# A change to a kernel

A Trainium2 kernel in raw Bass. Each change is traced through the code before it is run; then its result is given, and at the end why.

## The inputs

From the reference program:

~~~python
D_MODEL = 1024
BATCH = 1
SEQ = 512
DEPTH = 1
EPS = 1e-6
N_SUB = 3
D_FF = 2816
CHUNK = 64
HG_HEADS = 4
HG_DK = 128
HG_DV = 128
HG_QK = HG_HEADS * HG_DK
HG_WIDTH = HG_HEADS * HG_DV
GLA_HEADS = 4
GLA_DK = 64
GLA_DV = 128
GLA_K = GLA_HEADS * GLA_DK
GLA_V = GLA_HEADS * GLA_DV
GLA_RANK = 16
GLA_NORMALIZER = 16.0
IN_SPLITS = (HG_QK, HG_QK, HG_WIDTH, HG_WIDTH,
             GLA_K, GLA_K, GLA_V, GLA_V, GLA_RANK,
             D_MODEL, D_MODEL)
IN_WIDTH = sum(IN_SPLITS)
IN_OFFSETS = tuple(int(o) for o in np.cumsum(IN_SPLITS)[:-1])
kernel_name = 'hybrid_hgrn2_gla_macaron_adaln'
_drawn_inputs = setup_inputs
def setup_inputs(seed: int = 0) -> dict:
    key = jax.random.key(seed)
    ks = jax.random.split(key, 20)
    D = D_MODEL
    def w(k, shape, fan_in, s=1.0):
        return jax.random.normal(k, shape, jnp.float32) * (s * fan_in ** -0.5)
    return {
        'x': jax.random.normal(ks[0], (BATCH, SEQ, D), jnp.float32),
        'c': jax.random.normal(ks[1], (BATCH, D), jnp.float32),
        'w_ada': w(ks[2], (DEPTH, D, N_SUB * 3 * D), D, 0.5),
        'b_ada': 0.02 * jax.random.normal(ks[3], (DEPTH, N_SUB * 3 * D), jnp.float32),
        'norm_gains': 1.0 + 0.02 * jax.random.normal(ks[4], (DEPTH, N_SUB, D), jnp.float32),
        'ffn1_w_in': w(ks[5], (DEPTH, D, 2 * D_FF), D),
        'ffn1_w_down': w(ks[6], (DEPTH, D_FF, D), D_FF),
        'w_in_mix': w(ks[7], (DEPTH, D, IN_WIDTH), D),
        'w_gk_up': w(ks[8], (DEPTH, GLA_RANK, GLA_K), GLA_RANK),
        'b_gk_up': 0.1 * jax.random.normal(ks[9], (DEPTH, GLA_K), jnp.float32),
        'lb_logits': 0.5 * jax.random.normal(ks[10], (DEPTH + 1, HG_QK), jnp.float32),
        'hg_norm': 1.0 + 0.02 * jax.random.normal(ks[11], (DEPTH, HG_DV), jnp.float32),
        'gla_norm': 1.0 + 0.02 * jax.random.normal(ks[12], (DEPTH, GLA_DV), jnp.float32),
        'w_up_hg': w(ks[13], (DEPTH, HG_WIDTH, D), HG_WIDTH),
        'w_up_gla': w(ks[14], (DEPTH, GLA_V, D), GLA_V),
        'w_out': w(ks[15], (DEPTH, D, D), D),
        'ffn2_w_in': w(ks[16], (DEPTH, D, 2 * D_FF), D),
        'ffn2_w_down': w(ks[17], (DEPTH, D_FF, D), D_FF),
        'final_norm': 1.0 + 0.02 * jax.random.normal(ks[18], (D,), jnp.float32),
    }
def setup_inputs(seed=0):
    import zlib
    import numpy as np
    out = dict(_drawn_inputs(seed))
    spreads = {}
    factors = {'b_ada': 3.137,
     'norm_gains': 8.0,
     'b_gk_up': 8.0,
     'lb_logits': 8.0,
     'hg_norm': 8.0,
     'gla_norm': 8.0,
     'final_norm': 2.906}
    for name, (base, spread) in spreads.items():
        noise = np.random.default_rng([zlib.crc32(name.encode()), seed]).standard_normal(out[name].shape)
        drawn = base * np.exp(spread * noise) if base else spread * noise
        out[name] = __import__('jax').numpy.asarray(drawn.astype(out[name].dtype))
    for name, factor in factors.items():
        out[name] = (out[name] * factor).astype(out[name].dtype)
    return out
~~~

## The kernel

This version passes the check below. Parts that the changes do not touch are left out, as marked.

~~~python
import concourse.bass as bass
from concourse import mybir
def trunk_program(nc, x, c, w_ada, b_ada, norm_gains, ffn1_w_in, ffn1_w_down, w_in_mix, w_gk_up, b_gk_up,
                  lb_logits, hg_norm, gla_norm, w_up_hg, w_up_gla, w_out, ffn2_w_in, ffn2_w_down,
                  final_norm, out):
    F32, F32R, BF16, I8 = mybir.dt.float32, mybir.dt.float32r, mybir.dt.bfloat16, mybir.dt.int8
    ACT, ALU = mybir.ActivationFunctionType, mybir.AluOpType
    ds = bass.ds
    P = 128
    T = x.shape[1]
    D = x.shape[2]
    DB = D // P
    TT = T // P
    FF = ffn1_w_down.shape[1]
    FB = FF // P
    CW = 256
    NP = FF // CW
    CHUNK = 64
    NC = T // CHUNK
    HEADS = 4
    EPS = 1e-6
    UNIT = DB * CW
    AW = 512
    LN_FLOOR = 2.0 ** -63
    xv = x[0]
    ada = w_ada[0]
    widths = (512, 512, 512, 512, 256, 256, 512, 512, 16, D, D)
    at = [sum(widths[:i]) for i in range(len(widths))]
    HQ, HF, HI, HG, GQ, GK, GV, GG, GLOW, RHG, RGLA = at
    N_F1IN = 0
    N_F1DOWN = N_F1IN + 2 * NP
    N_MIX = N_F1DOWN + 12
    MIX = [("hf", HF, 0), ("hq", HQ, 0), ("vh", HI, 0), ("gh", HG, 0), ("hf", HF, 1), ("hq", HQ, 1),
           ("vh", HI, 1), ("gh", HG, 1), ("low", GLOW, 0), ("gk", GK, 0), ("gq", GQ, 0), ("vg", GV, 0),
           ("gg", GG, 0), ("vg", GV, 1), ("gg", GG, 1)]
    N_END = N_MIX + len(MIX)
    N_OUT = N_END + 12
    N_F2IN = N_OUT + 4
    N_F2DOWN = N_F2IN + 2 * NP
    N_UNITS = N_F2DOWN + 12
# ... lines 41 to 43 left out
    RANK = 16
    from contextlib import ExitStack
    ctx = ExitStack()
    with ctx:
        def sb(name, shape, dt=F32):
            return ctx.enter_context(nc.sbuf_tensor(name, shape, dt))
        def sem(name):
            return ctx.enter_context(nc.semaphore(name))
        X = sb("X", [P, DB, T])
        RAW = [sb(f"RAW{s}", [P, UNIT]) for s in range(2)]
        WH = [sb(f"WH{s}", [P, UNIT], F32R) for s in range(2)]
        WL = [sb(f"WL{s}", [P, UNIT], F32R) for s in range(2)]
        S = sb("S", [P, T])
        PT = sb("PT", [P, 124])
        PST = sb("PST", [124, P])
        MOD = sb("MOD", [P, 9 * DB])
        AV = sb("AV", [P, 4, DB])
        GATE = sb("GATE", [P, 3, DB])
        COND = sb("COND", [P, DB])
        IDENT = sb("IDENT", [P, P])
        ONES = sb("ONES", [P, P])
        MASKF = sb("MASKF", [P, 64])
        MASK = sb("MASK", [P, 6, 64], I8)
        MASKD = sb("MASKD", [P, P], I8)
        RST = sb("RST", [P, T], BF16)
# ... lines 69 to 71 left out
        EPST = sb("EPST", [P, 1])
        LB = sb("LB", [P, HEADS])
        OML = sb("OML", [P, HEADS])
        LBD = sb("LBD", [P, HEADS])
        GT = sb("GT", [P, 2, NC])
        FT = sb("FT", [P, 2, NC])
        GKW = sb("GKW", [RANK, 256])
        H_BYTES = DB * T * 4
        ARENA = 106496
        arena = sb("arena", [P, (ARENA + 2 * H_BYTES) // 4])
        base = arena_offset(nc, arena)
        def place(name, shape, offset, dt=F32):
            return nc.alloc_sbuf_tensor_at(name, shape, dt, offset=base + offset)
        HO = ARENA
        HH = place("HH", [P, DB, T], HO, F32R)
        HL = place("HL", [P, DB, T], HO + H_BYTES, F32R)
        OUTT = place("OUTT", [P, TT, D], HO)
        UH = place("UH", [P, FB, T], 0, F32R)
        UL = place("UL", [P, FB, T], FB * T * 4, F32R)
        NT = 2 * FB * T * 4 - 8192
        TN = place("TN", [P, 2, T], NT)
        HFULL = place("HFULL", [P, 2, T], NT + 4096)
        SG = place("SG", [P, 2, T], 2 * FB * T * 4)
        RMS = place("RMS", [P, T], 2 * FB * T * 4)
        ADAW = [place(f"ADAW{s}", [P, 2, AW], 94208 + 4096 * s) for s in range(2)]
        YF = [place(f"YF{s}", [P, T], 94208 + 2048 * s) for s in range(2)]
        ACC = place("ACC", [P, AW], 102400)
        ADA0 = place("ADA0", [P, 4, DB, AW], 0)
        XST = place("XST", [P, TT, D], 65536)
        ACC0 = place("ACC0", [P, 4, AW], NT)
        QHG = place("QHG", [P, HEADS, T], 0)
        KHG = place("KHG", [P, HEADS, T], 8192)
        CHG = place("CHG", [P, HEADS, T], 16384)
        VHG = place("VHG", [P, TT, 512], 24576)
        QGL = place("QGL", [P, 2, T], 32768)
        KGL = place("KGL", [P, 2, T], 36864)
        CGL = place("CGL", [P, 2, T], 40960)
        VGL = place("VGL", [P, TT, 512], 45056)
        GO = place("GO", [P, 2 * HEADS, T], 53248)
        KP = place("KP", [P, 6, T], 69632)
        SC = place("SC", [P, TT * 640], 81920)
        QP = place("QP", [P, 6, T // 2], 92160)
        QU = place("QU", [P, T], 98304)
        KL = place("KL", [P, T], 100352)
        W256 = place("W256", [P, T], 102400)
        W512 = place("W512", [P, T], 104448)
        YH = [place("YHh", [P, HEADS, T], 8192, F32R), place("YHg", [P, HEADS, T], 0, F32R)]
        YL = [place("YLh", [P, HEADS, T], 16384, F32R), place("YLg", [P, HEADS, T], 24576, F32R)]
        MH = place("MH", [P, DB, T], 53248, F32R)
        ML = place("ML", [P, DB, T], 69632, F32R)
        RG = [place(f"RG{s}", [P, 2, T], 86016 + 4096 * s) for s in range(2)]
        PS = ctx.enter_context(nc.psum_tensor("PS", [P, 8, 512], F32))
        PC_C, PC_BADA, PC_GAIN, PC_FINAL, PC_HGN, PC_GLN, PC_BGK, PC_LB = 0, 8, 80, 104, 112, 113, 114, 116
        raw_in = [sem("raw_in0"), sem("raw_in1")]
        unit_hi = sem("unit_hi")
        unit_lo = sem("unit_lo")
        unit_done = sem("unit_done")
        small_in, x_in, ada0_in, gkw_in = sem("small_in"), sem("x_in"), [sem(f"ada0_in{j}") for j in range(8)], sem("gkw_in")
        ada_in = [sem(f"ada_in{s}") for s in range(2)]
        consts, constd = sem("consts"), sem("constd")
        small_t, small_ready, cond_ready, lb_ready = sem("small_t"), sem("small_ready"), sem("cond_ready"), sem("lb_ready")
        ada_acc, ada_red, mod_ready = sem("ada_acc"), sem("ada_red"), sem("mod_ready")
        xt_done, xready = sem("xt_done"), sem("xready")
        sq_ready, sacc = sem("sq_ready"), sem("sacc")
        ssq_done, v_ready, r_ready, x_ln, x_rms = sem("ssq_done"), sem("v_ready"), sem("r_ready"), sem("x_ln"), sem("x_rms")
        av_ready, t_ready, h_hi, h_lo = sem("av_ready"), sem("t_ready"), sem("h_hi"), sem("h_lo")
# ... lines 138 to 149 left out
        LEVELS = [64, 32, 16, 8, 4, 2]
        def slot(n):
            return n % 2
        def raw_count(n):
            return 16 * (n // 2 + 1)
        def blocks(ap, size):
            return ap.rearrange("p (n b) -> p n b", b=size)
        PREPS = [dict(q=QHG[:, h, :], k=KHG[:, h, :], c=CHG[:, h, :]) for h in range(HEADS)] + \
                [dict(q=QGL[:, g, :], k=KGL[:, g, :], c=CGL[:, g, :]) for g in range(2)]
        PREP_NEEDS = [2, 2, 6, 6, 11, 11]
        V_NEEDS = [3, 3, 7, 7, 12, 12, 14, 14]
        G_NEEDS = [4, 4, 8, 8, 13, 13, 15, 15]
        def prep_of(a):
            return a if a < HEADS else HEADS + (a - HEADS) // 2
        def rows_of(a):
            return slice(0, P) if a < HEADS else slice(64 * (a % 2), 64 * (a % 2) + 64)
        def before_prep(p):
            return {1: 0, 2: 1, 3: 2, 4: 3, 5: 5}[p]
        def norm_in(a):
            if a < HEADS:
                return CHG[:, a, :], KHG[:, a, :]
            return QHG[:, a - HEADS, :], VHG[:, a - HEADS, :]
        STAGES_AT = [(29, 30, 31, 33, 39), (41, 45, 46, 48, 51), (60, 61, 62, 65, 70), (77, 80, 83, 85, 88),
                     (95, 96, 97, 101, 109), (103, 104, 105, 111, 116), (114, 115, 117, 119, 126),
                     (120, 121, 122, 128, 131)]
        GK_AT = 79
        ORDER = ("E0 E1 a0 b0 E2 V0 A0 E3 a1 Q0 b1 T0 E4 U0 V1 A1 Q1 E5 T1 a2 U1 b2 E6 V2 A2 E7 Q2 a3 T2 b3 U2 E8 "
                 "V3 G0 G1 A3 E9 Q3 a4 T3 E10 b4 U3 V4 A4 E11 V5 A5 E12 Q4 a5 T4 b5 U4 Q5 E13 V6 T5 A6 U5 V7 A7 "
                 "E14 Q6 T6 U6 Q7 T7 U7").split()
        def mix_banks(j):
            return (2, 3) if j % 2 == 0 else (0, 1)
# ... lines 181 to 189 left out
        def _(sp):
            def load(n, nslot, dst_cols, src, wait=None):
                if wait is not None:
                    sp.wait_ge(unit_lo, wait)
                sp.dma_start(dst_cols, src).then_inc(raw_in[nslot], 16)
            def cols(w, col, kb0=0, nk=DB, width=CW):
                return w.rearrange("(k p) n -> p k n", p=P)[:, kb0:kb0 + nk, col] if not isinstance(col, int) \
                    else w.rearrange("(k p) n -> p k n", p=P)[:, kb0:kb0 + nk, col:col + width]
            def raw(n, nk=DB, width=CW):
                return RAW[slot(n)][:, 0:nk * width].rearrange("p (k c) -> p k c", c=width)
            for t in range(TT):
# ... lines 201 to 209 left out
            def load_ada(acc, col):
                for j in range(4):
                    sp.wait_ge(ada_acc, acc + 2 * j - 2)
                    sp.dma_start(ADAW[j % 2][:, :, :], ada_rows[:, 2 * j:2 * j + 2, col]).then_inc(ada_in[j % 2], 16)
# ... lines 214 to 217 left out
            def load_down(base_n, i, w, last=False):
                for q in range(2):
                    for piece, (kb0, nk) in enumerate(((0, 8), (8, 8), (16, FB - 16))):
                        n = base_n + 3 * q + piece
                        load(n, slot(n), raw(n, nk), cols(w, ds(2 * CW * i + q * CW, CW), kb0, nk), 6 * i + n - 1)
# ... lines 223 to 261 left out
        def raw_value(n, i_term=0):
            extra = 0
            for q in range(4):
                u = N_END + 3 * q + 2
                if u <= n and slot(u) == slot(n):
                    extra += 1
            return 16 * (n // 2 + 1 + extra) + i_term
# ... lines 269 to 273 left out
            def done(ins):
                cn[0] += 1
                ins.then_inc(consts, 1)
# ... lines 277 to 330 left out
        def _(pe):
            mm = nc.tensor.matmul
            def weights(n, width=CW):
                hi = WH[slot(n)][:, :].rearrange("p (k c) -> p k c", c=width)
                lo = WL[slot(n)][:, :].rearrange("p (k c) -> p k c", c=width)
                return hi, lo
            def three(ps, whi, wlo, ahi, alo, start, stop):
                mm(ps, whi, ahi, start=start, stop=False)
                mm(ps, whi, alo, start=False, stop=False)
                return mm(ps, wlo, ahi, start=False, stop=stop)
            def unit(n, value, banks, ahi, alo, kb0=0, nk=DB, first=True, last=True, wait_h=None,
                     width=CW, before=None):
                pe.wait_ge(unit_lo, value)
                whi, wlo = weights(n, width)
                for k in range(nk):
                    if before is not None:
                        before(k)
                    if wait_h is not None:
                        pe.wait_ge(h_lo, wait_h + k + 1)
                    for m in range(max(width // P, 1)):
                        w = slice(m * P, min((m + 1) * P, width))
                        rows = w.stop - w.start
                        ins = three(PS[0:rows, banks[m], :], whi[:, k, w], wlo[:, k, w], ahi[:, kb0 + k, :],
                                    alo[:, kb0 + k, :], first and k == 0, last and k == nk - 1)
                ins.then_inc(unit_done, 1)
            def unit_v(n, banks, before):
                pe.wait_ge(unit_lo, n + 1)
                whi, wlo = weights(n)
                for t in range(TT):
                    ps = PS[:, banks[t // 2], (t % 2) * CW:(t % 2 + 1) * CW]
                    tok = slice(t * P, (t + 1) * P)
                    for k in range(DB):
                        if k % 4 == 0:
                            before(2 * t + k // 4)
                        mm(ps, HH[:, k, tok], whi[:, k, :], start=k == 0, stop=False)
                        mm(ps, HL[:, k, tok], whi[:, k, :], start=False, stop=False)
                        ins = mm(ps, HH[:, k, tok], wlo[:, k, :], start=False, stop=k == DB - 1)
                ins.then_inc(unit_done, 1)
            def sum_squares(g):
                pe.wait_ge(sacc, 9 * g + 9)
                mm(PS[:, 7, :], ONES[:, :], S[:, :], start=True, stop=True).then_inc(ssq_done, 1)
            pe.wait_ge(consts, 7)
            pe.wait_ge(small_in, 16 * 8)
# ... lines 374 to 382 left out
            for piece in range(4):
                pe.wait_ge(ada_acc, DB * (piece + 1))
                for m in range(4):
                    ins = mm(PS[:, 6, 4 * piece + m:4 * piece + m + 1], ACC0[:, piece, m * P:(m + 1) * P],
                             ONES[:, 0:1], start=True, stop=True)
                ins.then_inc(ada_red, 1)
            def ada_reduce(acc, mod):
                pe.wait_ge(ada_acc, acc)
                pe.wait_ge(mod_ready, mod)
                for m in range(4):
                    ins = mm(PS[:, 6, m:m + 1], ACC[:, m * P:(m + 1) * P], ONES[:, 0:1], start=True, stop=True)
                ins.then_inc(ada_red, 1)
            def ada_reduce_at(at, acc, mod):
                def go(k):
                    if k == at:
                        ada_reduce(acc, mod)
                return go
            def swiglu_in(base_n, which, count, with_ada):
                with pe.Fori(0, count) as i:
                    for half in range(2):
                        n = base_n + half
                        if half == 0:
                            pe.wait_ge(silu_done, 1 + NP * which + i)
                        else:
                            pe.wait_ge(umul_done, 1 + NP * which + i)
                        unit(n, 2 * i + n + 1, (2 * half, 2 * half + 1), HH, HL, wait_h=2 * DB * which if half == 0 else None,
                             before=ada_reduce_at(5, 5 * DB + DB * i, 4 + i) if with_ada and half == 1 else None)
            def down_pair(n0, q, value0, x_value, which, prologue=None):
                banks = (2 * q, 2 * q + 1)
                pe.wait_ge(xready, x_value)
                for piece, (kb0, nk) in enumerate(((0, 8), (8, 8), (16, FB - 16))):
                    if piece == 2:
                        pe.wait_ge(u_lo, 1 + NP * (which + 1))
                        pe.wait_ge(u_hi, NP * (which + 1))
                    unit(n0 + piece, value0 + piece, banks, UH, UL, kb0, nk, first=piece == 0, last=piece == 2)
                    if piece == 0 and prologue is not None:
                        prologue()
            swiglu_in(N_F1IN, 0, NP, True)
# ... lines 421 to 446 left out
            def score_diagonal(a):
                p, r = prep_of(a), rows_of(a)
                q, k = PREPS[p]["q"], PREPS[p]["k"]
                pe.wait_ge(near_done, 6 * a + 4)
                for t in range(TT):
                    tok = slice(t * P, (t + 1) * P)
                    ins = mm(PS[:, 5, tok], k[r, tok], q[r, tok], start=True, stop=True)
                ins.then_inc(score_done, 1)
# ... lines 455 to 471 left out
            def head_out(a):
                pe.wait_ge(mix_evac, V_NEEDS[a])
                pe.wait_ge(evac_v, a + 1)
                pe.wait_ge(evac_a, 2 * a + 2)
                if a:
                    pe.wait_ge(rs_ln, a)
                vv, hv = (VHG, a) if a < HEADS else (VGL, a - HEADS)
                for s in range(TT):
                    ins = mm(PS[:, 7, s * P:T], vv[:, s, hv * P:(hv + 1) * P], SC[:, s * T + s * P:(s + 1) * T],
                             start=s == 0, stop=s == TT - 1)
                ins.then_inc(pv_done, 1)
            def head_norm(a):
                pe.wait_ge(sq_o, a + 1)
                pe.wait_ge(og_done, a + 1)
                mm(PS[:, 7, :], ONES[:, :], norm_in(a)[0], start=True, stop=True).then_inc(n_done, 1)
            def gk_up():
                pe.wait_ge(gkw_in, 16)
                pe.wait_ge(mix_evac, mix_at["low", 0] + 1)
                pe.wait_ge(evac_a, 2 * HEADS - 3)
                pe.wait_ge(rs_ln, HEADS - 1)
                for g in range(2):
                    ins = mm(PS[:, 6 + g, :], GKW[:, g * P:(g + 1) * P], S[0:RANK, :], start=True, stop=True)
                ins.then_inc(gk_mm, 1)
# ... lines 495 to 525 left out
            for pair in range(DB // 2):
# ... lines 527 to 537 left out
                pe.wait_ge(merge, 1 + 3 * pair)
                pe.wait_ge(unit_lo, n + 3)
                whi, wlo = weights(n + 2)
                for br in range(2):
                    for k in range(HEADS):
                        for m in range(2):
                            w = slice(m * P, (m + 1) * P)
                            ins = three(PS[:, 4 + 2 * br + m, :], whi[:, HEADS * br + k, w], wlo[:, HEADS * br + k, w],
                                        YH[br][:, k, :], YL[br][:, k, :], k == 0, k == HEADS - 1)
                ins.then_inc(unit_done, 1)
            def merged(k):
                if k % 2 == 0:
                    pe.wait_ge(m_lo, 2 + k // 2)
                    pe.wait_ge(m_hi, 1 + k // 2)
            pe.wait_ge(sig_done, 9)
            with pe.Fori(0, 2) as i:
                for q in range(2):
                    n = N_OUT + q
                    pe.wait_ge(xready, 16 + 4 * i + 2 * q - 2)
                    unit(n, 2 * i + n + 1, (2 * q, 2 * q + 1), MH, ML, before=merged)
            sum_squares(2)
            swiglu_in(N_F2IN, 1, NP, False)
            pe.wait_ge(u_lo, 2 * NP)
            pe.wait_ge(u_hi, 2 * NP - 1)
            pe.wait_ge(silu_done, 1 + 2 * NP)
            def untranspose(b0):
                def go():
                    for b in (b0, b0 + 1):
                        pe.wait_ge(fin_y, b + 1)
                        if b >= 2:
                            pe.wait_ge(fin_ev, b - 1)
                        for t in range(TT):
                            ins = nc.tensor.transpose(PS[:, 4 + b % 2, t * P:(t + 1) * P],
                                                      YF[b % 2][:, t * P:(t + 1) * P], IDENT[:, :])
                        ins.then_inc(fin_t, 1)
                return go
# ... lines 574 to 584 left out
        def _(act):
            A = nc.scalar.activation
            chain = [0]
            def self_wait(ins):
                chain[0] += 1
                ins.then_inc(act_self, 1)
                act.wait_ge(act_self, chain[0])
# ... lines 592 to 594 left out
            def split_hi(n, raw_val, done_val=None, size=UNIT):
                act.wait_ge(raw_in[slot(n)], raw_val)
                if done_val is not None:
                    act.wait_ge(unit_done, done_val)
                A(WH[slot(n)][:, 0:size], RAW[slot(n)][:, 0:size], ACT.Copy).then_inc(unit_hi, 1)
            def down_size(piece):
                return (UNIT, UNIT, (FB - 16) * CW)[piece]
            def square(b, x_val, sq_free, ap=None):
                act.wait_ge(xready, x_val)
                act.wait_ge(sacc, sq_free)
                A(SG[:, b % 2, :], ap, ACT.Square).then_inc(sq_ready, 1)
            def rms(g):
                act.wait_ge(ssq_done, g + 1)
                A(RMS[:, :], PS[:, 7, :], ACT.Ln, bias=EPST[:, 0:1], scale=1.0 / D).then_inc(x_ln, 1)
                act.wait_ge(x_ln, g + 1)
                A(RMS[:, :], RMS[:, :], ACT.Exp, scale=-0.5).then_inc(x_rms, 1)
            def norm_blocks(g):
                act.wait_ge(av_ready, g + 1)
                for b in range(DB):
                    act.wait_ge(t_ready, DB * g + b + 1)
                    if b >= 2:
                        act.wait_ge(h_lo, DB * g + b - 1)
                    a, sh = AV[:, g, b:b + 1], MOD[:, 3 * DB * g + b:3 * DB * g + b + 1]
                    A(HFULL[:, b % 2, :], TN[:, b % 2, :], ACT.Identity, bias=sh, scale=a)
                    A(HH[:, b, :], TN[:, b % 2, :], ACT.Identity, bias=sh, scale=a).then_inc(h_hi, 1)
            tables = [""]
            def exp_ln_tables():
                if tables[0] != "exp_ln":
                    nc.scalar.preload_act_table_set("natural_log_exp_and_others")
                tables[0] = "exp_ln"
            def silu_tables():
                nc.scalar.preload_act_table_set("silu_and_others")
                tables[0] = "silu"
# ... lines 628 to 642 left out
            def swiglu_in(base_n, which, count, stop_split=False):
                with act.Fori(0, count) as i:
                    n = base_n
                    act.wait_ge(unit_done, 2 * i + n + 1)
                    act.wait_ge(u_lo, 1 + NP * which + i)
                    A(SG[:, :, :], PS[:, 0:2, :], ACT.Silu).then_inc(silu_done, 1)
                    split_hi(n + 2, 16 * i + raw_value(n + 2), 2 * i + n + 1)
                    split_hi(n + 3, 16 * i + raw_value(n + 3), 2 * i + n + 2)
                    act.wait_ge(umul_done, 1 + NP * which + i + 1)
                    A(UH[:, ds(2 * i, 2), :], SG[:, :, :], ACT.Copy).then_inc(u_hi, 1)
            swiglu_in(N_F1IN, 0, NP)
            def down(base_n, i, x0, sacc0, last=False, final=False):
                for q in range(2):
                    for piece in range(3):
                        n = base_n + 3 * q + piece
                        if piece < 2 and not (last and q == 1 and piece == 1):
                            split_hi(n + 2, 16 * 3 * i + raw_value(n + 2), 6 * i + n + 1,
                                     UNIT if q == 1 and piece == 1 else down_size((piece + 2) % 3))
                    for m in range(2):
                        b = 2 * q + m
                        if isinstance(i, int):
                            blk = X[:, 4 * i + b, :]
                        else:
                            blk = X[:, ds(4 * i + b, 1), :].rearrange("p a t -> p (a t)")
                        square(b, x0 + 4 * i + b + 1, sacc0 + 4 * i + b, blk)
                        if final:
                            g = 4 * i + b
                            if g >= 2:
                                act.wait_ge(fin_t, g - 1)
                            A(YF[g % 2][:, :], blk, ACT.Copy, scale=PT[:, PC_FINAL + g:PC_FINAL + g + 1]).then_inc(fin_y, 1)
                            if g >= 2:
                                final_copy(g - 2)
                    if not (last and q == 1):
                        split_hi(n + 2, 16 * 3 * i + raw_value(n + 2), 6 * i + n + 1)
            def final_copy(b):
                act.wait_ge(fin_t, b + 1)
                A(OUTT[:, :, b * P:(b + 1) * P], PS[:, 4 + b % 2, :].rearrange("p (t f) -> p t f", f=P), ACT.Copy)\
                    .then_inc(fin_ev, 1)
# ... lines 681 to 713 left out
            def unit_size(n):
                return DB * RANK if n == N_MIX + mix_at["low", 0] else UNIT
# ... lines 716 to 729 left out
            def near_factors(p):
                exp_ln_tables()
                act.wait_ge(diffs, 12 * p + 6)
                A(QP[:, :, :], QP[:, :, :], ACT.Exp).then_inc(exps, 1)
                for l, B in enumerate(LEVELS):
                    act.wait_ge(diffs, 12 * p + 7 + l)
                    kk = blocks(KP[:, l, :], B)[:, :, 0:B // 2]
                    A(kk, kk, ACT.Exp).then_inc(exps, 1)
            def copy_far(a):
                act.wait_ge(score_done, 6 * a + 5)
                act.wait_ge(evac_v, a + 1)
                diag = SC[:, :].rearrange("p (i x) -> p i x", x=5 * P)
                A(diag[0:64, :, 64:P], PS[0:64, 6, 0:256].rearrange("p (i x) -> p i x", x=64), ACT.Copy)
                A(SC[:, :].rearrange("p (i x) -> p i x", x=2 * T + 2 * P)[:, :, P:2 * P],
                  PS[:, 6, 256:512].rearrange("p (i x) -> p i x", x=P), ACT.Copy).then_inc(evac_a, 1)
                act.wait_ge(score_done, 6 * a + 6)
                A(SC[:, 0:2 * T].rearrange("p (i x) -> p i x", x=T)[:, :, T // 2:T],
                  PS[:, 4, :].rearrange("p (i x) -> p i x", x=T // 2), ACT.Copy).then_inc(evac_a, 1)
            def squares(a):
                act.wait_ge(pv_done, a + 1)
                A(norm_in(a)[0], PS[:, 7, :], ACT.Square).then_inc(sq_o, 1)
            def inverse_rms(a):
                exp_ln_tables()
                act.wait_ge(n_done, a + 1)
                rs = norm_in(a)[1]
                A(rs, PS[:, 7, :], ACT.Ln, bias=EPST[:, 0:1], scale=1.0 / P).then_inc(rs_ln, 1)
                act.wait_ge(rs_ln, a + 1)
                A(rs, rs, ACT.Exp, scale=-0.5).then_inc(rs_ready, 1)
            def output_hi(a):
                act.wait_ge(yf_ready, a + 1)
                A(YH[a // HEADS][:, a % HEADS, :], GO[:, a, :], ACT.Copy).then_inc(y_hi, 1)
            def decay_gla(g):
                exp_ln_tables()
                act.wait_ge(gk_mm, 1)
                if g:
                    act.wait_ge(gk_sub, 2)
                A(S[:, :], PS[:, 6 + g, :], ACT.Abs, bias=PT[:, PC_BGK + g:PC_BGK + g + 1]).then_inc(gk_abs, 1)
                act.wait_ge(gk_abs, g + 1)
                self_wait(A(S[:, :], S[:, :], ACT.Exp, scale=-1.0))
                A(S[:, :], S[:, :], ACT.Ln, bias=ONES[:, 0:1]).then_inc(gk_ln, 1)
# ... lines 770 to 789 left out
            with act.Fori(0, 2) as i:
                for q in range(2):
                    for b in range(2):
                        n = N_END + 3 * q + b
                        act.wait_ge(unit_done, 6 * i + n + 1)
                        act.wait_ge(m_lo, 1 + 2 * i + q)
                        A(RG[b][:, :, :], PS[:, 2 * b:2 * b + 2, :], ACT.Sigmoid).then_inc(sig_done, 1)
                        split_hi(n + 2, 64 * i + raw_value(n + 2), 6 * i + n + 1)
                    n = N_END + 3 * q + 2
                    split_hi(n + 2, 64 * i + raw_value(n + 2), 6 * i + n + 1)
                    act.wait_ge(merge, 1 + 6 * i + 3 * q + 3)
                    A(MH[:, ds(4 * i + 2 * q, 2), :], RG[0][:, :, :], ACT.Copy).then_inc(m_hi, 1)
            tables[0] = "sigmoid"
            exp_ln_tables()
# ... lines 804 to 823 left out
        def _(dve):
            V = nc.vector
            chain = [0]
            def self_wait(ins):
                chain[0] += 1
                ins.then_inc(dve_self, 1)
                dve.wait_ge(dve_self, chain[0])
            def split_lo(n, value, done_val=None, size=UNIT):
                if done_val is not None:
                    dve.wait_ge(unit_done, done_val)
                dve.wait_ge(unit_hi, value)
                s = slot(n)
                V.tensor_tensor(WL[s][:, 0:size], RAW[s][:, 0:size], WH[s][:, 0:size].bitcast(F32), ALU.subtract)\
                    .then_inc(unit_lo, 1)
            def add_square(b, sq_val, acc_val):
                dve.wait_ge(sq_ready, sq_val)
                dve.wait_ge(sacc, acc_val)
                V.tensor_tensor(S[:, :], S[:, :], SG[:, b % 2, :], ALU.add).then_inc(sacc, 1)
            def clear_s():
                V.memset(S[:, :], 0.0).then_inc(sacc, 1)
            def normalise(g, between=None):
                dve.wait_ge(x_rms, g + 1)
                def lo(b):
                    dve.wait_ge(h_hi, DB * g + b + 1)
                    V.tensor_tensor(HL[:, b, :], HFULL[:, b % 2, :], HH[:, b, :].bitcast(F32), ALU.subtract).then_inc(h_lo, 1)
                for b in range(DB):
                    if b >= 2:
                        dve.wait_ge(h_hi, DB * g + b - 1)
                    V.tensor_tensor(TN[:, b % 2, :], X[:, b, :], RMS[:, :], ALU.mult).then_inc(t_ready, 1)
                    if b:
                        lo(b - 1)
                    if b == 4 and between is not None:
                        between()
                lo(DB - 1)
            def scale_vector(g):
                V.scalar_tensor_tensor(AV[:, g, :], MOD[:, 3 * DB * g + DB:3 * DB * g + 2 * DB], 1.0,
                                       PT[:, PC_GAIN + DB * g:PC_GAIN + DB * (g + 1)], ALU.add, ALU.mult).then_inc(av_ready, 1)
            dve.wait_ge(small_t, 1)
            V.tensor_copy(PT[:, :], PS[:, 5, 0:124]).then_inc(small_ready, 1)
            dve.wait_ge(small_ready, 1)
            V.tensor_tensor(LBD[:, :], PT[:, PC_LB:PC_LB + HEADS], PT[:, PC_LB + HEADS:PC_LB + 2 * HEADS],
                            ALU.subtract).then_inc(lb_ready, 1)
            dve.wait_ge(cond_ready, 3)
            V.tensor_scalar(LB[:, :], LB[:, :], LN_FLOOR, None, ALU.max).then_inc(lb_ready, 1)
            def ada_term(k, acc_tile, w, acc_val):
                if k == 0:
                    V.tensor_scalar(acc_tile, w, COND[:, 0:1], None, ALU.mult).then_inc(ada_acc, 1)
                else:
                    dve.wait_ge(ada_acc, acc_val)
                    V.scalar_tensor_tensor(acc_tile, w, COND[:, k:k + 1], acc_tile, ALU.mult, ALU.add).then_inc(ada_acc, 1)
            for piece in range(4):
                for k in range(DB):
                    if k % 4 == 0:
                        dve.wait_ge(ada0_in[2 * piece + k // 4], 16)
                    ada_term(k, ACC0[:, piece, :], ADA0[:, piece, k, :], DB * piece + k)
            dve.wait_ge(ada_red, 4)
            V.tensor_tensor(MOD[:, 0:2 * DB], PS[:, 6, 0:2 * DB], PT[:, PC_BADA:PC_BADA + 2 * DB], ALU.add)\
                .then_inc(mod_ready, 4)
            dve.wait_ge(mod_ready, 4)
            scale_vector(0)
            split_lo(0, 1)
            normalise(0, between=lambda: split_lo(1, 2))
            def ada_piece(red_val, in_val, acc0):
                dve.wait_ge(ada_red, red_val)
                for k in range(DB):
                    j = k // 2
                    if k % 2 == 0:
                        dve.wait_ge(ada_in[j % 2], in_val + 16 * (j // 2 + 1))
                    ada_term(k, ACC[:, :], ADAW[j % 2][:, k % 2, :], acc0 + k)
            def add_ada_bias(i, piece):
                dve.wait_ge(ada_red, i + piece + 1)
                V.tensor_tensor(MOD[:, ds(4 * i + 4 * piece, 4)], PS[:, 6, 0:4], PT[:, ds(4 * i + PC_BADA + 4 * piece, 4)],
                                ALU.add).then_inc(mod_ready, 1)
            ada_piece(4, 0, 4 * DB)
            def swiglu_in(base_n, which, with_ada):
                with dve.Fori(0, NP) as i:
                    n = base_n
                    split_lo(n + 2, 2 * i + n + 3, 2 * i + n + 1)
                    if with_ada:
                        add_ada_bias(i, 4)
                        ada_piece(i + 5, 32 * i + 32, DB * i + 5 * DB)
                    dve.wait_ge(silu_done, 1 + NP * which + i + 1)
                    dve.wait_ge(unit_done, 2 * i + n + 2)
                    V.tensor_tensor(SG[:, :, :], SG[:, :, :], PS[:, 2:4, :], ALU.mult).then_inc(umul_done, 1)
                    split_lo(n + 3, 2 * i + n + 4, 2 * i + n + 2)
                    dve.wait_ge(u_hi, NP * which + i + 1)
                    V.tensor_tensor(UL[:, ds(2 * i, 2), :], SG[:, :, :], UH[:, ds(2 * i, 2), :].bitcast(F32),
                                    ALU.subtract).then_inc(u_lo, 1)
            swiglu_in(N_F1IN, 0, True)
            def add_to_x(i, b, bank, gate, x_val=None):
                if isinstance(i, int):
                    xb, gg = X[:, 4 * i + b, :], GATE[:, gate, 4 * i + b:4 * i + b + 1]
                else:
                    xb = X[:, ds(4 * i + b, 1), :].rearrange("p a t -> p (a t)")
                    gg = GATE[:, gate, ds(4 * i + b, 1)]
                V.scalar_tensor_tensor(xb, PS[:, bank, :], gg, xb, ALU.mult, ALU.add).then_inc(xready, 1)
            def down(base_n, i, gate, sq0, sacc0, last=False, ada=False):
                for q in range(2):
                    for piece in range(3):
                        n = base_n + 3 * q + piece
                        if piece == 2:
                            dve.wait_ge(unit_done, 6 * i + n + 1)
                            for m in range(2):
                                add_to_x(i, 2 * q + m, 2 * q + m, gate)
                            for m in range(2):
                                b = 2 * q + m
                                add_square(b, sq0 + 4 * i + b + 1, sacc0 + 4 * i + b)
                        if not (last and q == 1 and piece >= 1):
                            nxt = (piece + 2) % 3
                            size = (FB - 16) * CW if nxt == 2 and not (q == 1 and piece > 0) else UNIT
                            split_lo(n + 2, 6 * i + n + 3, 6 * i + n + 1, size)
                        if ada and q == 0 and piece == 1:
                            add_ada_bias(i, NP + 4)
                            ada_piece(i + NP + 5, 32 * i + 32 * (NP + 1), DB * i + DB * (NP + 5))
            dve.wait_ge(mod_ready, 6)
            self_wait(V.tensor_scalar(GATE[:, 0, :], MOD[:, 2 * DB:3 * DB], 0.5, None, ALU.mult))
            clear_s()
            with dve.Fori(0, 2) as i:
                down(N_F1DOWN, i, 0, 8, 10, ada=True)
            scale_vector(1)
            normalise(1)
            dve.wait_ge(ada_red, NP + 7)
            V.tensor_tensor(MOD[:, 8 * DB + 4:9 * DB], PS[:, 6, 0:4], PT[:, PC_BADA + 8 * DB + 4:PC_BADA + 9 * DB],
                            ALU.add).then_inc(mod_ready, 1)
            dve.wait_ge(mod_ready, NP + 7)
            V.tensor_copy(GATE[:, 1, :], MOD[:, 5 * DB:6 * DB])
            self_wait(V.tensor_scalar(GATE[:, 2, :], MOD[:, 8 * DB:9 * DB], 0.5, None, ALU.mult))
            def decays(p):
                k, cc = PREPS[p]["k"], PREPS[p]["c"]
                if p < HEADS:
                    dve.wait_ge(mix_evac, PREP_NEEDS[p])
                    V.tensor_scalar(k, k, OML[:, p:p + 1], None, ALU.mult)
                    dve.wait_ge(logf, p + 1)
                V.tensor_tensor_scan(cc, RST[:, :], cc, 0.0, ALU.mult, ALU.add).then_inc(cum, 1)
                dve.wait_ge(cum, p + 1)
                tot = blocks(cc, CHUNK)[:, :, CHUNK - 1:CHUNK]
# ... lines 960 to 968 left out
                V.tensor_copy(GT[:, 1, 2:6:3], t1[:, 3:5])
                self_wait(V.tensor_tensor(GT[:, 1, 1:7:5], t1[:, 2:6:3], t1[:, 3:5], ALU.add))
                V.tensor_tensor(GT[:, 1, 0:8:7], GT[:, 1, 1:7:5], t1[:, 1:7:5], ALU.add).then_inc(gtab, 1)
            def decayed(p):
                q, k = PREPS[p]["q"], PREPS[p]["k"]
# ... lines 974 to 1014 left out
            def gate_out(a):
                dve.wait_ge(sq_o, a + 1)
                dve.wait_ge(mix_evac, G_NEEDS[a])
                V.tensor_tensor(GO[:, a, :], GO[:, a, :], PS[:, 7, :], ALU.mult).then_inc(og_done, 1)
            def finish(a):
                gain = PT[:, PC_HGN:PC_HGN + 1] if a < HEADS else PT[:, PC_GLN:PC_GLN + 1]
                dve.wait_ge(og_done, a + 1)
                dve.wait_ge(rs_ready, a + 1)
                V.scalar_tensor_tensor(GO[:, a, :], GO[:, a, :], gain, norm_in(a)[1], ALU.mult, ALU.mult).then_inc(yf_ready, 1)
            def output_lo(a):
                dve.wait_ge(y_hi, a + 1)
                V.tensor_tensor(YL[a // HEADS][:, a % HEADS, :], GO[:, a, :], YH[a // HEADS][:, a % HEADS, :].bitcast(F32),
                                ALU.subtract).then_inc(y_lo, 1)
            def decay_gla(g):
                cc = CGL[:, g, :]
                dve.wait_ge(gk_abs, g + 1)
                V.tensor_scalar(cc, PS[:, 6 + g, :], PT[:, PC_BGK + g:PC_BGK + g + 1], 0.0, ALU.add, ALU.min).then_inc(gk_sub, 1)
                dve.wait_ge(gk_sub, 2 * g + 1)
                dve.wait_ge(gk_ln, g + 1)
                V.tensor_tensor(cc, cc, S[:, :], ALU.subtract).then_inc(gk_sub, 1)
                dve.wait_ge(gk_sub, 2 * g + 2)
                self_wait(V.tensor_scalar(cc, cc, 1.0 / 16.0, None, ALU.mult))
# ... lines 1037 to 1058 left out
            with dve.Fori(0, 2) as i:
                for q in range(2):
                    for b in range(3):
                        n = N_END + 3 * q + b
                        if b == 2:
                            dve.wait_ge(unit_done, 6 * i + n + 1)
                            dve.wait_ge(sig_done, 1 + 4 * i + 2 * q + 2)
                            for br in range(2):
                                V.tensor_tensor(RG[br][:, :, :], RG[br][:, :, :], PS[:, 4 + 2 * br:6 + 2 * br, :],
                                                ALU.mult).then_inc(merge, 1)
                            dve.wait_ge(merge, 1 + 6 * i + 3 * q + 2)
                            V.tensor_tensor(RG[0][:, :, :], RG[0][:, :, :], RG[1][:, :, :], ALU.add).then_inc(merge, 1)
                        split_lo(n + 2, 6 * i + n + 3, 6 * i + n + 1)
                    dve.wait_ge(m_hi, 2 * i + q + 1)
                    V.tensor_tensor(ML[:, ds(4 * i + 2 * q, 2), :], RG[0][:, :, :],
                                    MH[:, ds(4 * i + 2 * q, 2), :].bitcast(F32), ALU.subtract).then_inc(m_lo, 1)
            clear_s()
            with dve.Fori(0, 2) as i:
                for q in range(2):
                    n = N_OUT + q
                    dve.wait_ge(unit_done, 2 * i + n + 1)
                    for m in range(2):
                        add_to_x(i, 2 * q + m, 2 * q + m, 1)
                    for m in range(2):
                        b = 2 * q + m
                        add_square(b, 16 + 4 * i + b + 1, 19 + 4 * i + b)
                    split_lo(n + 2, 2 * i + n + 3, 2 * i + n + 1)
            scale_vector(2)
            normalise(2)
            swiglu_in(N_F2IN, 1, False)
            clear_s()
            for i in range(2):
                down(N_F2DOWN, i, 2, 24, 28, last=i == 1)
            dve.wait_ge(ssq_done, 4)
            V.tensor_scalar(V4[:, :], PS[:, 7, 0:TT], 1.0 / D, EPS, ALU.mult, ALU.add).then_inc(v_ready, 1)
            dve.wait_ge(r_ready, 1)
            dve.wait_ge(fin_ev, DB)
            for t in (0, 1):
                V.tensor_scalar(OUTT[:, t, :], OUTT[:, t, :], R4[:, t:t + 1], None, ALU.mult).then_inc(fin_v, 1)
def arena_offset(nc, arena):
    size = arena.shape[1] * 4
    return (nc.sbuf_base - size) // 32 * 32
_INS = ["x", "c", "w_ada", "b_ada", "norm_gains", "ffn1_w_in", "ffn1_w_down", "w_in_mix", "w_gk_up", "b_gk_up",
        "lb_logits", "hg_norm", "gla_norm", "w_up_hg", "w_up_gla", "w_out", "ffn2_w_in", "ffn2_w_down", "final_norm"]
def kernel(**inputs):
# ... lines 1104 to 1109 left out
    for name in _INS:
        a = _np.ascontiguousarray(inputs[name])
        arrays[f"in_{name}_dram"] = a
        args.append(nc.dram_tensor(f"in_{name}_dram", a.shape, _mybir.dt.from_np(a.dtype), kind="ExternalInput").ap())
    args.append(nc.dram_tensor("out_0_dram", inputs["x"].shape, _mybir.dt.float32, kind="ExternalOutput").ap())
# ... lines 1115 to 1118 left out
~~~

## The check

Each version is built for the chip and then run in the instruction-level simulator with its race detector on. The run must end, and the outputs must be finite and agree with the reference within bounds. A version can fail by a data race, a semaphore race, a deadlock, NaN or inf, wrong values, a read of memory that it has not written, or a refusal by the build. The simulator fills memory that was never written with NaN and refuses most reads of bytes that still belong to an earlier tile.

## Change 1, to the kernel above

~~~diff
--- before.py
+++ after.py
@@ -126,6 +126,7 @@
         unit_hi = sem("unit_hi")
         unit_lo = sem("unit_lo")
         unit_done = sem("unit_done")
+        unit_half = sem("unit_half")
         small_in, x_in, ada0_in, gkw_in = sem("small_in"), sem("x_in"), [sem(f"ada0_in{j}") for j in range(8)], sem("gkw_in")
         ada_in = [sem(f"ada_in{s}") for s in range(2)]
         consts, constd = sem("consts"), sem("constd")
@@ -169,10 +170,10 @@
             if a < HEADS:
                 return CHG[:, a, :], KHG[:, a, :]
             return QHG[:, a - HEADS, :], VHG[:, a - HEADS, :]
-        STAGES_AT = [(29, 30, 31, 33, 39), (41, 45, 46, 48, 51), (60, 61, 62, 65, 70), (77, 80, 83, 85, 88),
-                     (95, 96, 97, 101, 109), (103, 104, 105, 111, 116), (114, 115, 117, 119, 126),
-                     (120, 121, 122, 128, 131)]
-        GK_AT = 79
+        STAGES_AT = [(29, 30, 31, 33, 39), (41, 45, 46, 48, 51), (60, 61, 62, 65, 70), (78, 81, 84, 86, 89),
+                     (96, 97, 98, 102, 110), (104, 105, 106, 112, 117), (115, 117, 118, 120, 127),
+                     (121, 122, 123, 129, 132)]
+        GK_AT = 80
         ORDER = ("E0 E1 a0 b0 E2 V0 A0 E3 a1 Q0 b1 T0 E4 U0 V1 A1 Q1 E5 T1 a2 U1 b2 E6 V2 A2 E7 Q2 a3 T2 b3 U2 E8 "
                  "V3 G0 G1 A3 E9 Q3 a4 T3 E10 b4 U3 V4 A4 E11 V5 A5 E12 Q4 a5 T4 b5 U4 Q5 E13 V6 T5 A6 U5 V7 A7 "
                  "E14 Q6 T6 U6 Q7 T7 U7").split()
@@ -353,6 +354,17 @@
                         ins = three(PS[0:rows, banks[m], :], whi[:, k, w], wlo[:, k, w], ahi[:, kb0 + k, :],
                                     alo[:, kb0 + k, :], first and k == 0, last and k == nk - 1)
                 ins.then_inc(unit_done, 1)
+            def unit_x(n, value, banks, ahi, alo, kb0=0, nk=DB, first=True, before=None):
+                pe.wait_ge(unit_lo, value)
+                whi, wlo = weights(n)
+                for m in range(2):
+                    for k in range(nk):
+                        if before is not None and m == 0:
+                            before(k)
+                        w = slice(m * P, (m + 1) * P)
+                        ins = three(PS[:, banks[m], :], whi[:, k, w], wlo[:, k, w], ahi[:, kb0 + k, :],
+                                    alo[:, kb0 + k, :], first and k == 0, k == nk - 1)
+                    ins.then_inc(unit_half if m == 0 else unit_done, 1)
             def unit_v(n, banks, before):
                 pe.wait_ge(unit_lo, n + 1)
                 whi, wlo = weights(n)
@@ -414,7 +426,9 @@
                     if piece == 2:
                         pe.wait_ge(u_lo, 1 + NP * (which + 1))
                         pe.wait_ge(u_hi, NP * (which + 1))
-                    unit(n0 + piece, value0 + piece, banks, UH, UL, kb0, nk, first=piece == 0, last=piece == 2)
+                        unit_x(n0 + piece, value0 + piece, banks, UH, UL, kb0, nk, first=False)
+                    else:
+                        unit(n0 + piece, value0 + piece, banks, UH, UL, kb0, nk, first=piece == 0, last=False)
                     if piece == 0 and prologue is not None:
                         prologue()
             swiglu_in(N_F1IN, 0, NP, True)
@@ -554,7 +568,7 @@
                 for q in range(2):
                     n = N_OUT + q
                     pe.wait_ge(xready, 16 + 4 * i + 2 * q - 2)
-                    unit(n, 2 * i + n + 1, (2 * q, 2 * q + 1), MH, ML, before=merged)
+                    unit_x(n, 2 * i + n + 1, (2 * q, 2 * q + 1), MH, ML, before=merged)
             sum_squares(2)
             swiglu_in(N_F2IN, 1, NP, False)
             pe.wait_ge(u_lo, 2 * NP)
@@ -791,10 +805,9 @@
                 for q in range(2):
                     for b in range(2):
                         n = N_END + 3 * q + b
-                        act.wait_ge(unit_done, 6 * i + n + 1)
+                        split_hi(n + 2, 64 * i + raw_value(n + 2), 6 * i + n + 1)
                         act.wait_ge(m_lo, 1 + 2 * i + q)
                         A(RG[b][:, :, :], PS[:, 2 * b:2 * b + 2, :], ACT.Sigmoid).then_inc(sig_done, 1)
-                        split_hi(n + 2, 64 * i + raw_value(n + 2), 6 * i + n + 1)
                     n = N_END + 3 * q + 2
                     split_hi(n + 2, 64 * i + raw_value(n + 2), 6 * i + n + 1)
                     act.wait_ge(merge, 1 + 6 * i + 3 * q + 3)
@@ -841,7 +854,7 @@
                 V.tensor_tensor(S[:, :], S[:, :], SG[:, b % 2, :], ALU.add).then_inc(sacc, 1)
             def clear_s():
                 V.memset(S[:, :], 0.0).then_inc(sacc, 1)
-            def normalise(g, between=None):
+            def normalise(g, vectors, between=None):
                 dve.wait_ge(x_rms, g + 1)
                 def lo(b):
                     dve.wait_ge(h_hi, DB * g + b + 1)
@@ -850,6 +863,8 @@
                     if b >= 2:
                         dve.wait_ge(h_hi, DB * g + b - 1)
                     V.tensor_tensor(TN[:, b % 2, :], X[:, b, :], RMS[:, :], ALU.mult).then_inc(t_ready, 1)
+                    if b == 1:
+                        vectors()
                     if b:
                         lo(b - 1)
                     if b == 4 and between is not None:
@@ -876,13 +891,14 @@
                     if k % 4 == 0:
                         dve.wait_ge(ada0_in[2 * piece + k // 4], 16)
                     ada_term(k, ACC0[:, piece, :], ADA0[:, piece, k, :], DB * piece + k)
-            dve.wait_ge(ada_red, 4)
-            V.tensor_tensor(MOD[:, 0:2 * DB], PS[:, 6, 0:2 * DB], PT[:, PC_BADA:PC_BADA + 2 * DB], ALU.add)\
-                .then_inc(mod_ready, 4)
-            dve.wait_ge(mod_ready, 4)
-            scale_vector(0)
-            split_lo(0, 1)
-            normalise(0, between=lambda: split_lo(1, 2))
+            def vectors0():
+                dve.wait_ge(ada_red, 4)
+                V.tensor_tensor(MOD[:, 0:2 * DB], PS[:, 6, 0:2 * DB], PT[:, PC_BADA:PC_BADA + 2 * DB], ALU.add)\
+                    .then_inc(mod_ready, 4)
+                dve.wait_ge(mod_ready, 4)
+                scale_vector(0)
+                split_lo(0, 1)
+            normalise(0, vectors0, between=lambda: split_lo(1, 2))
             def ada_piece(red_val, in_val, acc0):
                 dve.wait_ge(ada_red, red_val)
                 for k in range(DB):
@@ -917,16 +933,18 @@
                     xb = X[:, ds(4 * i + b, 1), :].rearrange("p a t -> p (a t)")
                     gg = GATE[:, gate, ds(4 * i + b, 1)]
                 V.scalar_tensor_tensor(xb, PS[:, bank, :], gg, xb, ALU.mult, ALU.add).then_inc(xready, 1)
-            def down(base_n, i, gate, sq0, sacc0, last=False, ada=False):
+            def down(base_n, i, gate, sq0, sacc0, half0, last=False, ada=False):
                 for q in range(2):
                     for piece in range(3):
                         n = base_n + 3 * q + piece
                         if piece == 2:
-                            dve.wait_ge(unit_done, 6 * i + n + 1)
-                            for m in range(2):
-                                add_to_x(i, 2 * q + m, 2 * q + m, gate)
                             for m in range(2):
                                 b = 2 * q + m
+                                if m == 0:
+                                    dve.wait_ge(unit_half, half0 + 2 * i + q + 1)
+                                else:
+                                    dve.wait_ge(unit_done, 6 * i + n + 1)
+                                add_to_x(i, b, b, gate)
                                 add_square(b, sq0 + 4 * i + b + 1, sacc0 + 4 * i + b)
                         if not (last and q == 1 and piece >= 1):
                             nxt = (piece + 2) % 3
@@ -939,9 +957,8 @@
             self_wait(V.tensor_scalar(GATE[:, 0, :], MOD[:, 2 * DB:3 * DB], 0.5, None, ALU.mult))
             clear_s()
             with dve.Fori(0, 2) as i:
-                down(N_F1DOWN, i, 0, 8, 10, ada=True)
-            scale_vector(1)
-            normalise(1)
+                down(N_F1DOWN, i, 0, 8, 10, 0, ada=True)
+            normalise(1, lambda: scale_vector(1))
             dve.wait_ge(ada_red, NP + 7)
             V.tensor_tensor(MOD[:, 8 * DB + 4:9 * DB], PS[:, 6, 0:4], PT[:, PC_BADA + 8 * DB + 4:PC_BADA + 9 * DB],
                             ALU.add).then_inc(mod_ready, 1)
@@ -1076,19 +1093,20 @@
             with dve.Fori(0, 2) as i:
                 for q in range(2):
                     n = N_OUT + q
-                    dve.wait_ge(unit_done, 2 * i + n + 1)
-                    for m in range(2):
-                        add_to_x(i, 2 * q + m, 2 * q + m, 1)
                     for m in range(2):
                         b = 2 * q + m
+                        if m == 0:
+                            dve.wait_ge(unit_half, 4 + 2 * i + q + 1)
+                        else:
+                            dve.wait_ge(unit_done, 2 * i + n + 1)
+                        add_to_x(i, b, b, 1)
                         add_square(b, 16 + 4 * i + b + 1, 19 + 4 * i + b)
                     split_lo(n + 2, 2 * i + n + 3, 2 * i + n + 1)
-            scale_vector(2)
-            normalise(2)
+            normalise(2, lambda: scale_vector(2))
             swiglu_in(N_F2IN, 1, False)
             clear_s()
             for i in range(2):
-                down(N_F2DOWN, i, 2, 24, 28, last=i == 1)
+                down(N_F2DOWN, i, 2, 24, 28, 8, last=i == 1)
             dve.wait_ge(ssq_done, 4)
             V.tensor_scalar(V4[:, :], PS[:, 7, 0:TT], 1.0 / D, EPS, ALU.mult, ALU.add).then_inc(v_ready, 1)
             dve.wait_ge(r_ready, 1)
~~~

### Trace

1. Hunks in order.
 - Adds semaphore `unit_half`.
 - Shifts late entries of `STAGES_AT` by 1 or 2, and `GK_AT` 79 to 80.
 - Adds PE `unit_x`: all k for bank m=0, then all k for m=1, with separate increments.
 - `down_pair` piece 2 uses `unit_x`; so does the `N_OUT` loop.
 - ACT gate loop: `split_hi(n + 2, ...)` moves ahead of the `m_lo` wait and Sigmoid, and the bare `unit_done` wait goes.
 - `normalise` takes `vectors`, called after the TN writes of b=0 and b=1.
 - The MOD/AV vector work of g=0, with `ada_red` and `mod_ready` waits and `split_lo(0, 1)`, goes into `vectors0`; g=1, 2 pass `scale_vector`.
 - DVE `down` and the N_OUT loop handle one m at a time on `unit_half`, then `unit_done`.

2. `unit_half` counts. PE posts one per `unit_x`: four in the first down phase (2 i by 2 q), four in N_OUT, four in the second down phase. DVE waits `half0 + 2 * i + q + 1` with half0=0: 1, 2, 3, 4. N_OUT waits `4 + 2 * i + q + 1`: 5 to 8. Half0=8: 9 to 12. Only PE increments, and in order. The counts agree.

3. Does the half release expose a bank conflict? At q=0, DVE reads bank 0 after the m=0 matmuls while PE writes bank 1; at q=1 the banks are 2 and 3. The Trainium skill's PSUM page says different banks do not collide. MATMULs complete in program order and the increment sits on the last matmul of bank 2q, so that bank is final.

4. Accumulation flags. Piece 0 starts each bank at k=0, piece 1 continues, and piece 2 has `first=False` with stop at k=nk-1. For N_OUT, `first` defaults to True, so each bank starts its own group at k=0. A start clears only its own bank. `before` runs at m=0 over all k, so m=1 reads MH/ML blocks already waited for.

5. Can the per-m order deadlock? DVE: `add_to_x(0)`, then `add_square(0)`, which waits for `sq_ready`. ACT `square(0)` needs `xready` at x0+4i+1, posted by `add_to_x(0)`, and a `sacc` value from the add of an earlier square. ACT's earlier splits need `unit_done` of pieces 0 and 1 and RAW data released by DVE's earlier `split_lo`. In the final phase, ACT at g=2 needs `fin_t` 1, which comes from PE transposes needing `fin_y` 1 and 2, both posted after squares 0 and 1. The exact prologue placement is not printed, but square m=0 no longer depends on anything later. No printed cycle forms. The X write of block b+1 and ACT's read of block b are different slices.

6. ACT gate loop. Was the wait for the gate matmuls lost with the removed line? `split_hi` has `done_val = 6 * i + n + 1`, and its body runs `act.wait_ge(unit_done, done_val)`. For i=0, q=0, b=0 that is N_END+1, as before. Sigmoid follows on the same queue, so the read of `PS[:, 2 * b:2 * b + 2, :]` is still covered. At i=0, q=1, `split_hi` now precedes the `m_lo` wait for 2; the raw load needs DVE's older `unit_lo`, and the order of `unit_hi` increments is the same. DVE's closing `split_lo` of q=0 needs only the q=0 closing `split_hi`, issued before the merge wait. This closes.

7. `STAGES_AT` and `GK_AT`: the values stay ascending within each tuple, but how `stages_at` consumes them is left out, so nothing rests on this.

8. `normalise` at g=1 and g=2: does the late AV stall ACT for ever? `norm_blocks` waits `av_ready`, then `t_ready`. DVE writes TN[0] and TN[1] with no h_hi wait at b<2, then posts `av_ready`, and only then runs `lo(0)`. There is no cycle. SG and RMS share 90112, but RMS is written after `ssq_done`, which follows all the `sacc` increments.

9. `normalise` at g=0: the TN writes of b=0 and b=1 now precede `dve.wait_ge(ada_red, 4)`. What bytes are those? FB=22, so UH and UL occupy 2*22*512*4 = 90112 bytes and NT = 90112-8192 = 81920. `TN` covers 81920 to 86016. `ACC0 = place("ACC0", [P, 4, AW], NT)` covers 81920 to 90112. TN[0] is exactly ACC0 piece 0, and TN[1] is piece 1.

10. Who still reads ACC0? PE: `mm(PS[:, 6, ...], ACC0[:, piece, m * P:(m + 1) * P], ...)`, four matmuls per piece after `ada_acc` 8, 16, 24, 32. Each piece posts `ada_red`. The old DVE waited for `ada_red` 4 before any TN write; that closed the write-after-read. Now the only wait between the last `ada_term` and `TN[:, 0, :]` is `dve.wait_ge(x_rms, 1)`.

11. Could `x_rms` 1 imply that the ACC0 reads are over? It comes from ACT `rms(0)`, which waits `ssq_done` 1, posted by PE `sum_squares(0)`. That call is not printed, but it must precede `swiglu_in(N_F1IN, ...)`, since HH is needed there, and everything printed between the piece loop and that call is definitions. It therefore lies in the unprinted lines before the piece loop. PE's `ssq_done` is thus posted before its ACC0 matmuls, and `x_rms` says nothing about them. PE waiting on `ada_acc` orders the sums before PE's reads, not PE's reads before DVE's later writes.

12. Other routes: DVE's `small_t`, `cond_ready` and `ada0_in` waits all precede the final sums and report no ACC0 read. HFULL (86016 to 90112) is written by ACT after `av_ready`, which follows `ada_red` 4, so pieces 2 and 3 stay safe. Pieces 0 and 1 do not: TN[0] and TN[1] writes are unordered with the PE reads of the same bytes.

13. Forecast weighing: the half-unit handoff and gate loop close on their counts. The overwrite of ACC0 by TN before `ada_red` has no ordering edge on any schedule, even where PE happens to be early. Wrong shift values could follow, but the race detector should meet the unordered pair first. The residual doubt is an unseen wait in ACT's preparation of `rms(0)`.

Verdict before the run: it fails with a data race (chance of passing: 6 in 100).

### Result

The version failed with a data race.

~~~text
RaceCondition: Single-core race (core 0)
WRITE(TN_54) without proper synchronization with prior op READ(ACC0_65) which is PE instruction #35, but this WRITE is only synchronized with PE instructions through #34.
Prior Instruction I-673 :  PE Matmult wait:S[ada_acc]>=8 out=[dt.float32@PS_set+3072:[[4096, 128], [1, 1]]] in=[dt.float32@ONES_set:[[128, 128], [1, 1]], dt.float32@ACC0_65_set:[[2048, 128], [1, 128]]] start_tensor_calc=True stop_tensor_calc=True tile_size=(128, 128) tile_position=(0, 0) 
Current Instruction I-5028 : DVE TensorTensor wait:S[x_rms]>=1 out=[dt.float32@TN_54_set:[[1024, 128], [1, 512]]] in=[dt.float32@X_set:[[4096, 128], [1, 512]], dt.float32@RMS_57_set:[[512, 128], [1, 512]]] op=AluOpType.mult  update:S[t_ready]++1
~~~

## Trying a fix

Steps 9 to 12 found this fault. PE #35 is the piece 0 matmul reading `ACC0` after `ada_acc` 8; the DVE write of `TN` waits only for `x_rms` 1, covering PE through #34. A repair needs `ada_red` 2 before the first two `TN` writes.

~~~diff
--- before.py
+++ after.py
@@ -899,4 +899,5 @@
                 scale_vector(0)
                 split_lo(0, 1)
+            dve.wait_ge(ada_red, 2)
             normalise(0, vectors0, between=lambda: split_lo(1, 2))
             def ada_piece(red_val, in_val, acc0):
~~~

The second `ada_red` increment sits on the last piece 1 matmul, so both overwritten pieces have been read; `vectors0` still waits for 4 before `av_ready` lets ACT write `HFULL` over pieces 2 and 3. The new wait needs only `ada_acc` 16, posted earlier by DVE, so it closes no cycle. At g=1 and g=2, `unit_done` already covers PE's reads of UL and ML. The remaining risk is a second fault in the left-out users of `STAGES_AT`. Chance of passing: 88 in 100.

The patched version passed the check.

The run confirms that the wait closes the race and that the rest of the change passes the check; the patched version was not run on a chip. It cures the fault, since both `ACC0` pieces under `TN` are read first. It gives up the overlap of the first `TN` writes with those reads; the `AV` work stays late. A finer place is inside `normalise` at g=0, with one wait per block: block 0 needs only `ada_red` 1, and block 1 needs 2. The new wait needs more than `ada_acc` 16, since PE must first pass its earlier waits, some of them in left-out lines. The kernel before the change waited for `ada_red` 4 at that same place, so the patch still adds no cycle.

## Why change 1 failed

A write over bytes that another engine still reads needs an edge from that read. Before the change, `dve.wait_ge(ada_red, 4)` ahead of `normalise(0, ...)` supplied it for `TN`, which is placed at `NT` like `ACC0`. Values on a chip could be wrong too: the Trainium skill's page "Trainium Architecture — The Big Picture" calls engines parallel and unsynchronised access to the same memory a real hazard. PE could then sum `TN` values into bank 6 of `PS`, from which DVE fills `MOD`.

The trace in hindsight. The forecast was right. Steps 9 to 11 decided it. Step 11 inferred an unprinted `sum_squares(0)`; the PE instruction numbers in the message agree with that placement.

Step 5 is wrong in the phrase "needing `fin_y` 1 and 2": in `untranspose` the increment of `fin_t` stands inside the loop over b, so `fin_t` 1 needs only `fin_y` 1. The conclusion there is unaffected.

The result settles step 13's doubt about an unseen wait before `rms(0)`: none orders this pair. The patched version, which keeps the other edits, passed the check with the half-unit handoff and the gate loop of steps 2 to 6.

To carry over. When a change moves a semaphore wait later past reads or writes on the same engine, list every buffer placed over the bytes they touch, and check that the remaining waits, directly or through other engines, still order them after each conflicting access that the moved wait covered.
